# A change to a kernel

A Trainium2 kernel in raw Bass for eight cores. Each change is traced through the code before it is run; then its result is given, and at the end why.

## The inputs

From the reference program:

~~~python
D_MODEL = 1024
BATCH = 1
SEQ = 1024
DEPTH = 1
EPS = 1e-6
CONV_DIM = 512
CONV_WIDTH = 31
NSA_HEADS = 8
NSA_KV_HEADS = 2
HEAD_DIM = 64
NSA_GROUP = NSA_HEADS // NSA_KV_HEADS
NSA_Q_DIM = NSA_HEADS * HEAD_DIM
NSA_KV_DIM = NSA_KV_HEADS * HEAD_DIM
CMP_LEN = 32
CMP_STRIDE = 16
CMP_HIDDEN = 128
SEL_BLOCK = 64
SEL_TOPK = 16
WINDOW = 512
Q_BLOCK = 128
FORCE_SCORE = 1e4
LRU_DIM = 512
LRU_HEADS = 8
LRU_BLOCK = LRU_DIM // LRU_HEADS
LRU_CONV_WIDTH = 4
LRU_C = 8.0
FFN_DIM = ((-(-8 * D_MODEL // 3)) + 255) // 256 * 256
IN_SIZES = [2 * CONV_DIM, NSA_Q_DIM, 6 * NSA_KV_DIM, 3 * NSA_HEADS, LRU_DIM, LRU_DIM]
IN_DIM = sum(IN_SIZES)
IN_SPLITS = [int(v) for v in np.cumsum(IN_SIZES)[:-1]]
N_BRANCH = 3
kernel_name = "hybrid_conv_nsa_rglru_adaln"
~~~

The reference program's inputs, by name, type and shape, before any split over the cores:

~~~text
x: float32 [1, 1024, 1024]
c: float32 [1, 1024]
w_mod: float32 [1, 1024, 6144]
b_mod: float32 [1, 6144]
norm_mix: float32 [1, 1024]
norm_ffn: float32 [1, 1024]
w_in: float32 [1, 1024, 3352]
conv_w_dw: float32 [1, 31, 512]
conv_b_dw: float32 [1, 512]
conv_ln_g: float32 [1, 512]
conv_ln_b: float32 [1, 512]
conv_w_out: float32 [1, 512, 1024]
nsa_pe_k: float32 [1, 32, 64]
nsa_w_ck1: float32 [1, 2048, 128]
nsa_w_ck2: float32 [1, 128, 64]
nsa_pe_v: float32 [1, 32, 64]
nsa_w_cv1: float32 [1, 2048, 128]
nsa_w_cv2: float32 [1, 128, 64]
nsa_w_out: float32 [1, 512, 1024]
lru_w_conv: float32 [1, 4, 512]
lru_b_conv: float32 [1, 512]
lru_w_a: float32 [1, 8, 64, 64]
lru_b_a: float32 [1, 512]
lru_w_x: float32 [1, 8, 64, 64]
lru_b_x: float32 [1, 512]
lru_lam: float32 [1, 512]
lru_w_out: float32 [1, 512, 1024]
w_merge: float32 [1, 1024, 3072]
b_merge: float32 [1, 3072]
w_out: float32 [1, 1024, 1024]
w_ffn_in: float32 [1, 1024, 5632]
w_ffn_out: float32 [1, 2816, 1024]
final_norm: float32 [1024]
~~~

## The kernel

This version passes the check below. Parts that the changes do not touch are left out, as marked.

~~~python
from contextlib import ExitStack
import numpy as np
import concourse.bass as bass
from concourse import mybir
F32 = mybir.dt.float32
F32R = mybir.dt.float32r
ALU = mybir.AluOpType
ACT = mybir.ActivationFunctionType
NCORES = 8
P = 128
S = 1024
D = 1024
KT = D // P
NB = S // P
OWN = S - P
HW = 512
# ... lines 17 to 19 left out
TAPS = 31
HALO = TAPS - 1
NCV = P + HALO
LTAPS = 4
HD = 64
HEADS = 8
GROUP = 4
CMP_LEN, CMP_STRIDE = 32, 16
NL = CMP_LEN // 2
NCMP = (S - CMP_LEN) // CMP_STRIDE + 1
WIN = 512
KW = WIN + P
# ... lines 32 to 38 left out
C_KV = C_Q + HEADS * HD
# ... lines 40 to 44 left out
COL = {}
_n = 0
for _name, _len in (("valid", NB), ("keep", NB), ("b_sc0", KT), ("b_sh0", KT), ("norm_mix", KT), ("b_sc2", KT),
                    ("b_sh2", KT), ("b_g1", KT), ("b_g2", KT), ("norm_ffn", KT), ("conv_b", CC), ("ln_g", CC), ("ln_b", CC), ("lru_b", CC),
                    ("lru_ba", CC), ("lru_bx", CC), ("lam", CC), ("conv_w", CC * TAPS), ("lru_w", CC * LTAPS),
                    ("pe_k", NL), ("pe_v", NL)):
    COL[_name] = (_n, _len)
    _n += _len
# ... lines 53 to 61 stand in the diff
UNITS += [f"wo{h}{k}" for h in range(2) for k in QK]
for _i in range(NF + 2):
    if _i < NF:
        UNITS += [f"fi{_i}{k}" for k in QK]
    if _i >= 2:
        UNITS += [f"fo{_i - 2}{f}" for f in range(2)]
AT = {name: u for u, name in enumerate(UNITS)}
WHOLE = ("w1", "mod", "g", "a", "lg", "q", "out_", "wo")
SPLIT = [u for u, name in enumerate(UNITS) if not name.startswith(WHOLE)]
PE_USED = np.cumsum([not name.startswith("mod") for name in UNITS]).tolist()
# ... lines 72 to 74 left out
    slot, before, count, last = {}, {}, {}, {}
# ... lines 76 to 86 left out
        last[i] = u
    return slot, before, count
RAW_SLOT, RAW_BEFORE, RAW_COUNT = slots(range(len(UNITS)), NRL, NRLX, True)
HI_SLOT, HI_BEFORE, _ = slots(SPLIT, NHI, NHIX, False)
MOD_REST = (("sc2", 4), ("sh2", 3), ("g1", 2), ("g2", 5))
NMP = 3
def build(nc):
    def dram(name, shape, kind="ExternalInput"):
        return nc.dram_tensor(name, shape, F32, kind=kind).ap()
    x_d = dram("x", [S, D])
# ... lines 97 to 108 left out
    with ctx:
# ... lines 110 to 114 left out
        flat = PS[:].rearrange("p b n -> p (b n)")
        HH = at("HH", [P, KT, S], F32R, 0)
        HL = at("HL", [P, KT, S], F32R, 32)
# ... lines 118 to 132 left out
        RA = at("RA", [P, S], F32, 152)
        RI = at("RI", [P, S], F32, 156)
        VST = at("VST", [P, S], F32, 166.5)
        VWT = at("VWT", [P, KW], F32, 170.5)
        V = at("V", [P, NB + KW // P, P], F32, 173)
        ST = at("ST", [P, NL, NCMP], F32, 179.5)
        ST2 = at("ST2", [P, NL, 2 * NCMP + 1], F32, 183.5)
# ... lines 140 to 144 left out
        CVI = at("CVI", [P, CC, NCV], F32, 128)
        CACC = at("CACC", [P, CC, P], F32, 130.5)
        HS = at("HS", [P, CC, P], F32, 201.25)
        OWNW = at("OWNW", [P, KT, NCV], F32, 116)
# ... lines 149 to 153 left out
        KALL = at("KALL", [P, S + KW], F32, 160)
# ... lines 155 to 163 left out
        MP = [at(f"MP{i}", [P, D], F32, kb) for i, kb in enumerate((42.5, 46.5, 145))]
        DIAG = [at("DIAG1", [P, KT, P], F32, 50.5), at("DIAG2", [P, KT, P], F32, 54.5)]
# ... lines 166 to 168 left out
        CSQ = at("CSQ", [P, CC, P], F32, 142)
# ... lines 170 to 185 left out
        CO = 203.25
        IDENT = at("IDENT", [P, P], F32, CO)
# ... lines 188 to 196 left out
        def col(name, i=0, n=1):
            a = COL[name][0] + i
            return COLS[:, a:a + n]
# ... lines 200 to 205 left out
        ROWOK, CB, QSC = sm(72, 1), sm(73, 2), sm(76, 4)
        NM, DEN, RR = [sm(80, 3), sm(83, 3)], [sm(86, 3), sm(89, 3)], [sm(92, 3), sm(95, 3)]
        GSC2, GSH2 = sm(100, 8), sm(108, 8)
        NEGB = sm(116, 8)
        SQ2 = sm(124, 4)
        GCOL = [sm(40, 8), sm(48, 8)]
# ... lines 212 to 226 left out
        mp_loaded = [sem(f"mp_loaded{i}") for i in range(NMP)]
        wax_loaded = [sem(f"wax_loaded{i}") for i in range(2)]
        class Chain:
            def __init__(c, eng, sm_):
                c.eng, c.s, c.n = eng, sm_, 0
            def link(c, ins):
                c.n += 1
                ins.then_inc(c.s, 1)
                c.eng.wait_ge(c.s, c.n)
        def unit_used(name):
            return s["w_mm"], PE_USED[AT[name]]
        def slot_free(eng, name, before):
            u = AT[name]
            if u in before:
                last = UNITS[before[u]]
                if last.startswith("mod"):
                    eng.wait_ge(s["mp_used"], KT * int(last[3]) + int(last[4]) + 1)
                else:
                    eng.wait_ge(*unit_used(last))
            elif u >= AT["fi00"]:
                eng.wait_ge(*unit_used("out_nsa11"))
        def raw(name):
            i = RAW_SLOT[AT[name]]
            return RAWU[:, i, :] if i < NRL else RAWX[:, i - NRL, :]
# ... lines 251 to 256 left out
        def wait_raw(eng, name):
            eng.wait_ge(raw_loaded[RAW_SLOT[AT[name]]], 16 * RAW_COUNT[AT[name]])
        def make_hi(act, name):
            wait_raw(act, name)
            slot_free(act, name, HI_BEFORE)
            act.activation(high_half(name), raw(name), ACT.Copy).then_inc(s["w_hi"], 1)
        def make_low(dve, name):
            u = AT[name]
            dve.wait_ge(s["w_hi"], SPLIT.index(u) + 1)
            dve.tensor_tensor(low_half(name), raw(name), high_half(name).bitcast(F32),
# ... lines 267 to 275 left out
        def positions(half):
            return slice(half * HW, (half + 1) * HW)
        def x_banks(i):
            b = 2 * ((i + 3) % 4)
            return flat[:, HW * b:HW * (b + 2)].rearrange("p (k n) -> p k n", k=KT)
        NST = HEADS
        TILES = [(0, k, P * k) for k in range(NB)] + [(1, k, S + P * k) for k in range(KW // P)] + [(2, 0, S + KW)]
# ... lines 283 to 285 left out
        for u in range(NST):
# ... lines 287 to 292 left out
        OI[NST - 1] = _t
        FILL = [[("gate", "lru", 0)], [("gate", "lru", 1)], [("gate", "conv", 0)], [("gate", "conv", 1)],
                [("gate", "nsa", 0)], [("gate", "nsa", 1)],
                [("out", "lru", 0), ("out", "lru", 1)], [("out", "conv", 0), ("out", "conv", 1)]]
        FILL_AT = {}
        for step in FILL:
            for job in step:
                FILL_AT[job] = len(FILL_AT)
# ... lines 301 to 311 stand in the diff
            sp.dma_start(COLS[:], cols_d).then_inc(s["cols_loaded"], 16)
            x_t = x_d.rearrange("(t p) d -> t p d", p=P)
            def load_x(i):
                if i >= 4:
                    sp.wait_ge(x_loaded[i % 4], 16 * (i // 4))
                sp.dma_start(X[:, i, :], x_t[i]).then_inc(x_loaded[i % 4], 16)
            def load_mod0(n):
                if n >= NWM:
                    sp.wait_ge(s["wm_used"], n - NWM + 1)
                if n >= 4:
                    sp.wait_ge(wm_loaded[n % 4], 16 * (n // 4))
                sp.dma_start(WM[:, n % NWM], mod0_d[n // 2, n % 2]).then_inc(wm_loaded[n % 4], 16)
            def load_unit(name):
                slot_free(sp, name, RAW_BEFORE)
                src = modr_d[int(name[3]), int(name[4])] if name.startswith("mod") else units_d[PE_USED[AT[name]] - 1]
                sp.dma_start(raw(name), src).then_inc(raw_loaded[RAW_SLOT[AT[name]]], 16)
            def load_wax(c):
                if c >= 2:
# ... lines 330 to 338 stand in the diff
            def load_b_merge(n):
                if n:
                    sp.wait_ge(s["fill_used"], FILL_AT["gate", BRANCH[n - 1], 1] + 1)
                else:
                    sp.wait_ge(*unit_used("a3"))
                    sp.wait_ge(s["own_ready"], 1)
                sp.dma_start(BM[:], bmerge_d[n].partition_broadcast(P)).then_inc(s["bm_loaded"], 16)
            sp.dma_start(CROW[0:1, :], c_d.unsqueeze(0)).then_inc(s["c_loaded"], 16)
            for i in range(NB):
                load_x(i)
            load_unit("lx0")
            for k in range(KT):
                if k and k % 2 == 0:
                    load_unit(f"lx{k // 2}")
                load_mod0(2 * k)
                load_mod0(2 * k + 1)
            sp.dma_start(W2[:].rearrange("p a b -> p (a b)"), w2_d).then_inc(s["w2_loaded"], 16)
            load_wax(0)
            load_wax(1)
            for u in range(AT["kc"], AT["q0"]):
                load_unit(UNITS[u])
                if UNITS[u] in ("w1k1", "g1"):
                    load_wax(2 + (UNITS[u] == "g1"))
            sp.wait_ge(s["vt_mm"], 2)
            sp.dma_start(WG[:].rearrange("p k n -> p (k n)"), wgate_d).then_inc(s["wg_loaded"], 16)
            for k in QK:
                load_unit(f"q{k}")
            sp.wait_ge(*unit_used("a3"))
            sp.wait_ge(s["own_ready"], 1)
            load_b_merge(0)
            fill_units = UNITS[AT["gate_lru00"]:AT["out_nsa00"]]
            for name in fill_units[0:8]:
# ... lines 371 to 381 stand in the diff
                    load_b_merge((u + 1) // 2)
            sp.wait_ge(s["att_mx"], NST)
            sp.dma_start(XO[:], x_t[NB - 1]).then_inc(s["xo_loaded"], 16)
            for u in range(AT["wo00"], len(UNITS)):
                load_unit(UNITS[u])
            sp.wait_ge(*unit_used("wo13"))
            sp.dma_start(FNB[:], fnorm_d.partition_broadcast(P)).then_inc(s["fn_loaded"], 16)
            for h in range(2):
                sp.wait_ge(s["fin_row"], h + 1)
                sp.dma_start(out_d[:, h * HW:(h + 1) * HW], OUTR[:, h * HW:(h + 1) * HW]).then_inc(s["out_stored"], 16)
            sp.wait_ge(s["out_stored"], 32)
        @block.gpsimd
        def _(pool):
            step = Chain(pool, s["const_step"])
            step.link(pool.memset(IDENT[:], 0.0))
            pool.affine_select(out=IDENT[:], in_=IDENT[:], compare_op=ALU.not_equal, fill=1.0, base=0,
# ... lines 398 to 402 left out
            for j in range(GROUP):
                for g in range(2):
                    made.link(pool.memset(QSC[g * HD:(g + 1) * HD, j:j + 1], HD ** -0.5 / SLOPES[4 * g + j]))
# ... lines 406 to 408 left out
            for o, n, b in ((BS[:], [[1, S]], -OWN), (BW[:], [[1, KW]], -WIN), (BC[:, 0:NCMP], [[CMP_STRIDE, NCMP]], CMP_LEN - 1 - OWN)):
# ... lines 410 to 415 left out
        def _(act):
            hi = lambda name: make_hi(act, name)
# ... lines 418 to 425 left out
            def turned_x(i):
                act.wait_ge(s["xt_mm"], i + 1)
                act.activation(XT[:, :, i * P:(i + 1) * P], x_banks(i), ACT.Copy).then_inc(s["xt_out_act"], 1)
# ... lines 429 to 451 left out
            for k in range(1, KT):
# ... lines 453 to 455 left out
                modulate(k, slice(0, S), 2)
            hi("kc")
            hi("vc")
# ... lines 459 to 461 left out
            for c in range(CC):
                if c < CC - 1:
                    act.wait_ge(s["lx_mm"], c + 1)
                else:
                    act.wait_ge(*unit_used("lx3"))
                for half in range(2):
                    last = act.activation(LXT[:, c, positions(half)], PS[:, c + 4 * half, :], ACT.Copy)
                last.then_inc(s["lx_out"], 1)
            def put(dst, bank, n, done, out):
                act.wait_ge(*done)
                act.activation(dst, flat[:, HW * bank:HW * bank + n], ACT.Copy).then_inc(s[out], 1)
            def put_window(dst, done, out):
                act.wait_ge(*done)
                act.activation(dst.rearrange("p (h n) -> p h n", h=2), PS[:, 4:6, 0:KW // 2], ACT.Copy).then_inc(s[out], 1)
            def lru_r(c):
                act.wait_ge(s["r_mm"], c + 1)
                if c == 0:
                    act.wait_ge(s["halved"], 1)
                if c:
                    act.wait_ge(s["lru_done"], c)
                act.activation(RA[:], PS[:, 6:8, :], ACT.Tanh, bias=col("lru_ba", c), scale=0.5).then_inc(s["r_out"], 1)
            def lru_i(c):
                act.wait_ge(s["i_mm"], c + 1)
                act.activation(RI[:], PS[:, 6:8, :], ACT.Tanh, bias=col("lru_bx", c), scale=0.5).then_inc(s["i_out"], 1)
                act.wait_ge(s["r_out"], c + 1)
                act.wait_ge(s["sp_ready"], 2)
                act.activation(LXT[:, c, :], RA[:], ACT.Tanh, bias=SP4[:, c:c + 1], scale=SP4[:, c:c + 1]).then_inc(s["lru_tanh"], 1)
                act.activation(RA[:], RA[:], ACT.Exp, bias=NSP4[:, c:c + 1], scale=NSP4[:, c:c + 1]).then_inc(s["lru_exp"], 1)
# ... lines 490 to 495 stand in the diff
                    o = 1 - g
                    act.dma_start(ST2[o * HD:(o + 1) * HD, :, g * NCMP:(g + 1) * NCMP], ST[g * HD:(g + 1) * HD]).then_inc(s["st_crossed"], 16)
            def hidden(a):
                b = 2 * a
                act.wait_ge(*unit_used("w1" + "kv"[a] + "1"))
                act.activation(CB[:, a:a + 1], PS[:, b, 2 * NCMP:2 * NCMP + 1], ACT.Copy).then_inc(s["cb_ready"], 1)
                act.wait_ge(s["cb_ready"], a + 1)
                if a:
                    act.wait_ge(s["cout_mm"], 1)
                act.activation(HID[:], PS[:, b, 0:2 * NCMP].rearrange("p (g n) -> p g n", g=2), ACT.Gelu_apprx_tanh,
                               bias=CB[:, a:a + 1]).then_inc(s["hid_ready"], 1)
            def gate_sigmoid(n):
                act.wait_ge(*unit_used(f"g{2 * n + 1}"))
                if n == 0:
                    act.wait_ge(s["vw_out"], 1)
                a = (0, 5)[n] * HW
                act.activation(SG[:, 2 * n:2 * n + 2, :].rearrange("p c n -> p (c n)"), flat[:, a:a + 2 * NCV], ACT.Tanh, scale=0.5).then_inc(s["g_out"], 1)
            def keep_v(n):
                act.wait_ge(s["vt_mm"], n + 1)
                if n == 0:
                    act.activation(V[:, 0:NB, :], PS[:, 4:6, :], ACT.Copy).then_inc(s["vt_out"], 1)
# ... lines 517 to 548 stand in the diff
            lru_root(3)
            gate_sigmoid(1)
            act.wait_ge(*unit_used("a3"))
            act.wait_ge(s["own_ready"], 1)
            put(LGTOK[:], 0, HW, unit_used("lg3"), "lg_out")
            act.wait_ge(s["lru_done"], CC)
            act.activation(KH[:], KALL[:], ACT.Copy).then_inc(s["att_hi"], 1)
            act.wait_ge(s["lgt_mm"], 1)
            act.activation(LGG[:].rearrange("p a b -> p (a b)"), PS[:, 4, :], ACT.Gelu_apprx_tanh).then_inc(s["lg_gelu"], 1)
            put(QTOK[:], 2, HW, unit_used("q3"), "q_out")
# ... lines 559 to 562 left out
            for j in range(GROUP):
                act.activation(QS[:, j, :], PS[:, 1, j * P:(j + 1) * P], ACT.Copy, scale=QSC[:, j:j + 1]).then_inc(s["qs_ready"], 1)
            act.wait_ge(s["cv_ready"], 2)
            for heads in Q_PARTS:
                act.wait_ge(s["qs_ready"], heads.stop)
                js = slice(heads.start, heads.stop)
                act.activation(QH[:, js], QS[:, js], ACT.Copy).then_inc(s["att_hi"], 1)
            def exps(u):
                j, g = divmod(u, 2)
                b, slope = u % 2, SLOPES[4 * g + j]
                act.wait_ge(s["att_mx"], u + 1)
                for n, (a, e) in enumerate(((0, S), (S, S + KW), (S + KW, S + KW + NCMP))):
                    act.activation(PB[:, b, a:e], PB[:, b, a:e], ACT.Exp, bias=NM[b][:, n:n + 1], scale=slope,
                                   accum_out=DEN[b][:, n:n + 1]).then_inc(s["att_ex"], 1)
            def turned_p(u, k):
# ... lines 578 to 582 left out
                act.activation(PT[:, q % 2, 0:n, :].rearrange("p a b -> p (a b)"),
                               PS[:, 4 + TI[u, k] % 2, 0:n * P], ACT.Copy).then_inc(s["att_ev"], 1)
            def turned_o(u):
                act.wait_ge(s["att_tg"], OI[u] + 1)
                act.activation(YN[:, u // 2, :], PS[:, 4 + OI[u] % 2, 0:P], ACT.Copy).then_inc(s["att_ev"], 1)
# ... lines 588 to 592 left out
            for u in range(NST):
                turned_p(u, 0)
                turned_p(u, 1)
                if u == 5:
                    act.wait_ge(s["small_used"], SMALL_AT["sum",] + 1)
# ... lines 598 to 614 left out
            act.activation(G1B[:], PS[:, 2:4, :], ACT.Copy, scale=0.5).then_inc(s["g1_ready"], 1)
            turned_o(NST - 1)
            act.wait_ge(s["att_pg"], NG * NST)
            act.wait_ge(s["g2_mm"], 1)
            act.activation(G2B[:], PS[:, 0:2, :], ACT.Copy).then_inc(s["g2_ready"], 1)
            for h in range(2):
                act.wait_ge(s["mt_mm"], h + 1)
                act.activation(MT[:, 4 * h:4 * h + 4, :].rearrange("p a b -> p (a b)"), PS[:, 2 + h, :], ACT.Copy).then_inc(s["m_out"], 1)
# ... lines 623 to 631 left out
            for k in range(KT):
                if k % 4 == 0:
                    act.wait_ge(s["x2t_mm"], k // 4 + 1)
                act.activation(HT2[:, k, :], PS[:, 4 + k // 4, (k % 4) * P:(k % 4 + 1) * P], ACT.Identity,
                               bias=GSH2[:, k:k + 1], scale=GSC2[:, k:k + 1]).then_inc(s["h2_plain"], 1)
                if k % 2 == 1:
                    act.wait_ge(s["h2_plain"], k + 1)
                    act.activation(H2H[:, k - 1:k + 1, :], HT2[:, k - 1:k + 1, :], ACT.Copy).then_inc(s["h2_hi"], 1)
            for k in QK:
                hi(f"fi1{k}")
            def silu(i):
                act.wait_ge(*unit_used(f"fi{i}3"))
# ... lines 644 to 646 left out
            def f_high(i):
                act.wait_ge(s["ft_mm"], i + 1)
                if i >= 2:
                    act.wait_ge(*unit_used(f"fo{i - 2}1"))
                act.activation(FH[:, i % 2].rearrange("p a b -> p (a b)"), PS[:, 2 + i % 2, 0:FB], ACT.Copy).then_inc(s["f_hi"], 1)
# ... lines 652 to 668 left out
        def _(pe):
# ... lines 670 to 680 left out
            def lx_products(c, k, half):
                wh, wl = halves(f"lx{k // 2}", 2)
                for n, (w, h) in enumerate(((wh, HH), (wl, HH), (wh, HL))):
                    ins = pe.matmul(PS[:, c + 4 * half, :], w[:, k % 2, c * P:(c + 1) * P], h[:, k, positions(half)],
# ... lines 685 to 694 left out
            for k in range(KT - 1):
                wait_unit(pe, f"lx{k // 2}")
# ... lines 697 to 724 left out
            def lru_gate(a, c):
                if a == 0:
                    pe.wait_ge(wax_loaded[c % 2], 16 * (c // 2 + 1))
                    if c == 0:
                        pe.wait_ge(s["lx_out"], CC)
                    else:
                        pe.wait_ge(s["i_out"], c)
                    pe.wait_ge(s["xr_ready"], c + 1)
                else:
                    pe.wait_ge(s["r_out"], c + 1)
                for half in range(2):
                    last = pe.matmul(PS[:, 6 + half, :], WAX[:, c % 2, a, :], XR[:, c % 2, half * HW:(half + 1) * HW], start=True, stop=True)
                last.then_inc(s["i_mm" if a else "r_mm"], 1)
            def compress_in(a):
                names = [f"w1{'kv'[a]}{i}" for i in range(2)]
                w = [raw(name).rearrange("p (l n) -> p l n", l=NL // 2) for name in names]
                for name in names:
                    wait_raw(pe, name)
                pe.wait_ge(s["st_ready"], 5 * a + 5)
                pe.wait_ge(s["st_crossed"], 32 * a + 32)
                for l in range(NL):
                    last = pe.matmul(PS[:, 2 * a, 0:2 * NCMP + 1], w[l // 8][:, l % 8, :], ST2[:, l, :],
                                     start=(l == 0), stop=(l == NL - 1))
                    if l % 8 == 7:
                        last.then_inc(s["w_mm"], 1)
            def compress_out(a):
                pe.wait_ge(s["hid_ready"], a + 1)
                if a == 0:
                    pe.wait_ge(s["w2_loaded"], 16)
                for g in range(2):
                    if a == 0:
                        last = pe.matmul(PS[g * HD:(g + 1) * HD, 1, P:P + NCMP], W2[:, 0, :], HID[:, g, :], start=True, stop=True)
                    else:
                        last = pe.matmul(PS[0:NCMP, 3, P + g * HD:P + (g + 1) * HD], HID[:, g, :], W2[:, 1, :], start=True, stop=True)
                last.then_inc(s["cout_mm"], 1)
            def conv_pair(kind, n, bank):
                for h in range(2):
                    name = f"{kind}{2 * n + h}"
                    wait_raw(pe, name)
                    w = raw(name).rearrange("p (k n) -> p k n", k=KT)
                    a = HW * bank + NCV * h
                    for k in range(KT):
                        last = pe.matmul(flat[:, a:a + NCV], w[:, k, :], OWNW[:, k, :], start=(k == 0), stop=(k == KT - 1))
                    last.then_inc(s["w_mm"], 1)
            pe.wait_ge(s["lx_out"], 2)
            chan("kc", full(0))
            lru_gate(0, 0)
            chan("vc", full(2))
            lru_gate(1, 0)
            chan("ks", full(4))
            lru_gate(0, 1)
# ... lines 776 to 791 stand in the diff
            last.then_inc(s["vt_mm"], 1)
            pe.wait_ge(s["kvc_ready"], 1)
            conv_pair("a", 0, 1)
            lru_gate(0, 3)
            compress_in(1)
            pe.wait_ge(s["vt_out"], 1)
            for k in range(KW // P):
                last = pe.transpose(PS[:, 4 + k // 4, (k % 4) * P:(k % 4 + 1) * P], VWT[:, k * P:(k + 1) * P], IDENT[:])
            last.then_inc(s["vt_mm"], 1)
            lru_gate(1, 3)
            compress_out(1)
# ... lines 803 to 805 left out
            def rows(out, parts, ha, hb, a=0, e=None):
                terms = []
                for (wh, wl), ks, cols in parts:
                    for i, k in enumerate(ks):
# ... lines 810 to 816 left out
            every = slice(0, HW)
            def by_two(out, name, ha, hb, n):
                wait_unit(pe, f"{name}{n}")
                parts = [(halves(f"{name}{i}", 2), (2 * i, 2 * i + 1), every) for i in QK]
                rows(out, parts, ha, hb, 6 * n, 6 * n + 6).then_inc(s["w_mm"], 1)
            def whole_two(out, name, h, n, nk, first=0):
                wait_raw(pe, f"{name}{n}")
                w = raw(f"{name}{n}").rearrange("p (k n) -> p k n", k=2)
# ... lines 825 to 828 left out
            pe.wait_ge(s["own_ready"], 1)
# ... lines 830 to 850 left out
            def scores(u):
# ... lines 852 to 864 left out
                pe.matmul(PS[:, 3, P:P + NCMP], q, KC[r, 0:NCMP], start=True, stop=True).then_inc(s["att_sc"], 1)
# ... lines 866 to 885 left out
            def turn_o(u):
                pe.wait_ge(s["att_ev"], OI[u] - 1)
                pe.wait_ge(s["att_oo"], u + 1)
                pe.transpose(PS[:, 4 + OI[u] % 2, 0:P], OT[:, (u // 2) % 2, :], IDENT[:]).then_inc(s["att_tg"], 1)
# ... lines 890 to 907 left out
            def small(u):
                pe.wait_ge(s["att_mx"], u + 2)
                for job in SMALL[u]:
# ... lines 911 to 915 left out
                    src = CACC if kind == "sum" else CSQ
# ... lines 917 to 919 left out
            def spread(v, bank, mm):
                pe.wait_ge(s["g_diag"], v + 1)
# ... lines 922 to 960 left out
            pe.wait_ge(s["att_mx"], NST)
# ... lines 962 to 964 left out
            pe.wait_ge(s["att_oo"], NST)
            pe.wait_ge(s["fill_used"], len(FILL_AT))
            pe.wait_ge(s["att_ev"], OI[NST - 1] + 1)
# ... lines 968 to 1027 left out
        def _(dve):
            main = Chain(dve, s["dve_step"])
            link = main.link
            low = lambda name: make_low(dve, name)
            dve.wait_ge(s["cols_loaded"], 16)
            for name in ("b_sc0", "b_sc2"):
                link(dve.tensor_scalar(col(name, 0, KT), col(name, 0, KT), 1.0, None, ALU.add))
            for name in ("lru_ba", "lru_bx", "ln_g", "ln_b"):
                link(dve.tensor_scalar(col(name, 0, CC), col(name, 0, CC), 0.5, None, ALU.mult))
            dve.sem_inc(s["halved"], 1)
            def mean_recip(src, tmp, recip):
                link(dve.tensor_scalar(tmp, src, 1.0 / D, EPS, ALU.mult, ALU.add))
# ... lines 1040 to 1046 left out
            def dot_c(w, out, bias):
                return dve.tensor_tensor_reduce(w, w, CROW[:], 1.0, bias, ALU.mult, ALU.add, out)
            def mod0_dot(n):
# ... lines 1050 to 1052 left out
                    dve.wait_ge(s["c_out"], 1)
                out, bias = (GSC0, "b_sc0") if n % 2 else (GSH0, "b_sh0")
                dot_c(WM[:, n % NWM], out[:, k:k + 1], col(bias, k)).then_inc(s["wm_used"], 1)
            def mod0_finish(k):
                dve.wait_ge(s["wm_used"], 2 * k + 2)
                sc = GSC0[:, k:k + 1]
                dve.tensor_tensor(sc, sc, col("norm_mix", k), ALU.mult).then_inc(s["gsc_ready"], 1)
            def h_low(k, ps, n, inc):
# ... lines 1061 to 1066 stand in the diff
            for i in range(NB):
                root_x(i)
                if i == 0:
                    dve.wait_ge(s["c_mm"], 1)
                    dve.tensor_copy(CROW[:], PS[:, 4:6, :].rearrange("p b n -> p (b n)")).then_inc(s["c_out"], 1)
                if i:
                    scale_x(i - 1)
                if i >= 2 and i % 2 == 0:
# ... lines 1075 to 1079 left out
            low("lx0")
# ... lines 1081 to 1086 left out
            for k in range(1, KT):
                if k < KT - 1:
                    mod0_dot(2 * k + 2)
                h_low(k, slice(0, S), 2 * k + 2, 2)
                if k < KT - 1:
                    mod0_dot(2 * k + 3)
                    mod0_finish(k + 1)
                    if k % 2:
# ... lines 1095 to 1100 stand in the diff
            link(dve.tensor_scalar(NEGB, col("valid", 0, NB), -1.0, -NEG, ALU.add, ALU.mult))
            dve.wait_ge(s["lam_exp"], 1)
            e, z, z2, p = SPT[2], SPT[3], SPT[4], SPT[5]
            link(dve.tensor_scalar(z, e, 2.0, None, ALU.add))
            link(dve.reciprocal(z, z))
            link(dve.tensor_tensor(z, z, e, ALU.mult))
            link(dve.tensor_tensor(z2, z, z, ALU.mult))
            link(dve.tensor_scalar(p, z2, 1.0 / 19, None, ALU.mult))
            for n in range(17, 1, -2):
                link(dve.scalar_tensor_tensor(p, p, 1.0 / n, z2, ALU.add, ALU.mult))
            link(dve.scalar_tensor_tensor(p, p, 1.0, z, ALU.add, ALU.mult))
            link(dve.tensor_scalar(z, SPT[0], 0.0, None, ALU.max))
            link(dve.scalar_tensor_tensor(p, p, 2.0, z, ALU.mult, ALU.add))
# ... lines 1114 to 1117 left out
            def lru_conv(c):
# ... lines 1119 to 1121 left out
                xr_chain.link(dve.tensor_tensor(tail, tail, col("valid", 0, NB).unsqueeze(2).to_broadcast([P, NB, LTAPS - 1]), ALU.mult))
                w = lambda n: col("lru_w", c * LTAPS + n)
                xr_chain.link(dve.tensor_scalar(xr, x0, w(LTAPS - 1), col("lru_b", c), ALU.mult, ALU.add))
                for sh in range(1, LTAPS):
                    ins = dve.scalar_tensor_tensor(xr[:, sh:S], x0[:, 0:S - sh], w(LTAPS - 1 - sh), xr[:, sh:S], ALU.mult, ALU.add)
                    if sh < LTAPS - 1:
                        xr_chain.link(ins)
                    else:
                        ins.then_inc(s["xr_ready"], 1)
                        dve.wait_ge(s["xr_ready"], c + 1)
            lru_chain = Chain(dve, s["lru_step"])
            def lru_scan(c, between=None):
                lk = lru_chain.link
                x0, xr = LXT[:, c, :], XR[:, c % 2, :]
                dve.wait_ge(s["i_out"], c + 1)
                lk(dve.scalar_tensor_tensor(RI[:], RI[:], 1.0, xr, ALU.add, ALU.mult))
                dve.wait_ge(s["lru_exp"], c + 1)
                lk(dve.tensor_tensor(xr, RA[:], RA[:], ALU.mult))
                dve.scalar_tensor_tensor(x0, xr, 1.0, x0, ALU.add, ALU.mult).then_inc(s["lru_v"], 1)
                first = RA[:].rearrange("p (b t) -> p b t", t=P)[:, :, 0]
                lk(dve.tensor_tensor(first, first, col("keep", 0, NB), ALU.mult))
                if between:
                    between()
                dve.wait_ge(s["lru_sqrt"], c + 1)
                lk(dve.tensor_tensor(RI[:], RI[:], x0, ALU.mult))
                lk(dve.tensor_tensor_scan(xr, RA[:], RI[:], 0.0, ALU.mult, ALU.add))
                dve.tensor_copy(HS[:, c, :], xr[:, OWN:S]).then_inc(s["lru_done"], 1)
            def stage(a):
                if a:
# ... lines 1151 to 1163 stand in the diff
                dve.wait_ge(s["g_out"], n + 1)
                a = (1, 4)[n] * HW
                src = flat[:, a:a + 2 * NCV].rearrange("p (c n) -> p c n", c=2)
                dst = CVI[:, 2 * n:2 * n + 2, :]
                dve.scalar_tensor_tensor(dst, SG[:, 2 * n:2 * n + 2, :], 1.0, src, ALU.add, ALU.mult).then_inc(s["cv_ready"], 1)
                dve.wait_ge(s["cv_ready"], n + 1)
                dve.tensor_scalar(dst[:, :, HALO:], dst[:, :, HALO:], 0.5, None, ALU.mult).then_inc(s["cv_masked"], 1)
                dve.tensor_scalar(dst[:, :, 0:HALO], dst[:, :, 0:HALO], col("valid", NB - 2), 0.5, ALU.mult, ALU.mult).then_inc(s["cv_masked"], 1)
                dve.wait_ge(s["cv_masked"], 2 * n + 2)
            def taps(pair, a, e):
                for t in range(a, e):
                    for i in range(2):
                        n, c = 2 * (pair * TAPS + t) + i, 2 * pair + i
                        src, w = CVI[:, c, t:t + P], col("conv_w", c * TAPS + t)
                        if t == 0:
                            ins = dve.tensor_scalar(CACC[:, c, :], src, w, col("conv_b", c), ALU.mult, ALU.add)
                        else:
# ... lines 1181 to 1216 stand in the diff
            bc = BC[:, 0:8 * (NB - 1)].rearrange("p (b t) -> p b t", t=8)
            dve.tensor_tensor(bs, bs, NEGB.unsqueeze(2).to_broadcast([P, NB, P]), ALU.add)
            dve.tensor_tensor(bw, bw, NEGB[:, NB - KW // P:].unsqueeze(2).to_broadcast([P, KW // P, P]), ALU.add)
# ... lines 1220 to 1239 stand in the diff
                dve.wait_ge(s["att_hi"], part + 2)
                js = slice(Q_PARTS[part].start, Q_PARTS[part].stop)
                dve.tensor_tensor(QL[:, js], QS[:, js], QH[:, js].bitcast(F32), ALU.subtract).then_inc(s["att_lo"], 1)
            taps(0, 22, 24)
            q_low(0)
            taps(0, 24, TAPS)
            att = Chain(dve, s["att_step"])
            dve.wait_ge(s["gate_out"], 1)
            att.link(dve.tensor_scalar(GT[:], GT[:], 0.5, 0.5, ALU.mult, ALU.add))
            def maxima(u):
                j, g = divmod(u, 2)
# ... lines 1251 to 1254 left out
                for n, (o, ps, bias) in enumerate((
                        (PB[:, b, 0:S], flat[:, 0:S], BS[:]),
                        (PB[:, b, S:S + KW], flat[:, S:S + KW], BW[:]),
                        (PB[:, b, S + KW:S + KW + NCMP], PS[:, 3, P:P + NCMP], BC[:, 0:NCMP]))):
                    dve.tensor_tensor_reduce(o, ps, bias, 1.0, -3e38, ALU.add, ALU.max, NM[b][:, n:n + 1]).then_inc(s["att_mxd"], 1)
                dve.wait_ge(s["att_mxd"], 3 * u + 3)
                dve.tensor_scalar(NM[b], NM[b], -SLOPES[4 * g + j], None, ALU.mult).then_inc(s["att_mx"], 1)
            def weights(u):
                j, g = divmod(u, 2)
# ... lines 1264 to 1268 left out
            def outputs(u):
                j, g = divmod(u, 2)
# ... lines 1271 to 1277 left out
                dve.scalar_tensor_tensor(o, PS[:, 6, 2 * HD:3 * HD], r[:, 2:3], o, ALU.mult, ALU.add).then_inc(s["att_oo"], 1)
# ... lines 1279 to 1291 left out
            def used(job):
                kind = job[0]
                if kind == "gate":
                    dve.wait_ge(*unit_used(f"gate_{job[1]}{job[2]}3"))
                else:
                    dve.wait_ge(*unit_used(f"out_{job[1]}{job[2]}1"))
                if kind == "gate":
# ... lines 1299 to 1301 left out
                    dve.tensor_tensor(GM[:, n, cs], PS[:, 7, :], BM[:, cs], ALU.add).then_inc(s["fill_used"], 1)
# ... lines 1303 to 1319 left out
            for u in range(NST):
# ... lines 1321 to 1326 left out
                if u == 7:
                    dve.wait_ge(s["ln_tanh"], 1)
                    dve.scalar_tensor_tensor(CACC[:], CSQ[:], 1.0, CACC[:], ALU.add, ALU.mult).then_inc(s["ln_silu"], 1)
                if u < 4:
                    taps(1, TAPS_FIRST + u * TAPS_STEP, TAPS_FIRST + (u + 1) * TAPS_STEP)
                if u == 6:
                    dve.wait_ge(s["ln_rstd"], 1)
                    link(dve.tensor_tensor(CACC[:], CACC[:], RS[:].unsqueeze(1).to_broadcast([P, CC, P]), ALU.mult))
                    for c in range(CC):
                        dve.tensor_scalar(CACC[:, c, :], CACC[:, c, :], col("ln_g", c), col("ln_b", c), ALU.mult, ALU.add).then_inc(s["ln_norm"], 1)
# ... lines 1337 to 1348 left out
            for h in range(2):
                dve.wait_ge(*unit_used(f"out_nsa{h}1"))
# ... lines 1351 to 1355 left out
            for h in range(2):
                cs = slice(h * HW, (h + 1) * HW)
                dve.wait_ge(*unit_used(f"wo{h}3"))
                link(dve.tensor_tensor(X1[:, cs], PS[:, 4 + h, :], G1B[:, cs], ALU.mult))
                dve.tensor_tensor(X1[:, cs], X1[:, cs], XO[:, cs], ALU.add).then_inc(s["x1_ready"], 1)
# ... lines 1361 to 1367 left out
            for n in QK:
                ks = slice(2 * n, 2 * n + 2)
                dve.wait_ge(s["h2_hi"], n + 1)
                dve.tensor_tensor(H2L[:, ks, :], HT2[:, ks, :], H2H[:, ks, :].bitcast(F32), ALU.subtract).then_inc(s["h2_lo"], 1)
# ... lines 1372 to 1393 left out
            for h in range(2):
                cs = slice(h * HW, (h + 1) * HW)
                dve.wait_ge(*unit_used(f"fo{NF - 1}{h}"))
                link(dve.tensor_tensor(OUTR[:, cs], PS[:, 6 + h, :], G2B[:, cs], ALU.mult))
                dve.tensor_tensor(X1[:, cs], X1[:, cs], OUTR[:, cs], ALU.add).then_inc(s["fin_ready"], 1)
# ... lines 1399 to 1469 left out
    for core in range(NCORES):
# ... lines 1471 to 1487 left out
~~~

## The check

Each version is built for the chip and then run in the instruction-level simulator with its race detector on. The run must end, and the outputs must be finite and agree with the reference within bounds. A version can fail by a data race, a semaphore race, a deadlock, NaN or inf, wrong values, a read of memory that it has not written, or a refusal by the build. The simulator fills memory that was never written with NaN and refuses most reads of bytes that still belong to an earlier tile.

## Change 1, to the kernel above

~~~diff
--- before.py
+++ after.py
@@ -53,9 +53,12 @@
 NCOL = _n
 UW = 1024
 QK = range(4)
-UNITS = [f"lx{k}" for k in QK] + ["kc", "vc", "mod00", "mod01", "ks", "mod02", "mod03", "vs", "mod04", "mod05"]
-UNITS += ["w1k0", "w1k1", "kw", "vw", "mod06", "mod07", "g0", "g1", "a0", "a1"]
-UNITS += ["w1v0", "w1v1", "g2", "g3", "a2", "a3"]
+NRV = 3
+def mods(a, e):
+    return [f"mod{n // KT}{n % KT}" for n in range(a, e)]
+UNITS = [f"lx{k}" for k in QK] + ["kc", "vc"] + mods(0, 2) + ["ks", "vs"] + mods(2, 6) + ["kw", "vw"] + mods(6, 10)
+UNITS += ["w1k0", "w1k1"] + mods(10, 14) + ["g0", "g1", "a0", "a1"] + mods(14, 17) + ["w1v0", "w1v1"] + mods(17, 20)
+UNITS += ["g2", "g3", "a2", "a3"] + mods(20, 24)
 UNITS += [f"lg{k}" for k in QK] + [f"q{k}" for k in QK]
 UNITS += [f"gate_{b}{h}{k}" for b in BRANCH for h in range(2) for k in QK]
 UNITS += [f"out_{b}{h}{k}" for b in BRANCH for h in range(2) for k in range(2)]
@@ -301,11 +304,18 @@
         SMALL = {4: [("sum",)], 5: [("var",)]}
         SMALL_AT = {job: n for n, u in enumerate(SMALL) for job in SMALL[u]}
         SMALL_COL = {job: 3 * HW + P * (2 + i) for u in SMALL for i, job in enumerate(SMALL[u])}
-        MOD_ROWS = [2, 3, 3, 3, 5, 5, 2, 1]
-        ROWS_LATE = [1, 1, 1, 1, 2, 2, 1, 1]
-        MOD_STEP = [[divmod(KT + sum(MOD_ROWS[:u]) + i, KT) for i in range(n)] for u, n in enumerate(MOD_ROWS)]
+        MOD_ROWS = [1] * NST
+        ROWS_LATE = [0, 0, 0, 1, 1, 1, 1, 1]
+        MOD_STEP = [[divmod(NRV * KT + sum(MOD_ROWS[:u]) + i, KT) for i in range(n)] for u, n in enumerate(MOD_ROWS)]
         TAPS_FIRST = 7
         TAPS_STEP = (TAPS - TAPS_FIRST) // 4
+        def stage_head(copy, a, g):
+            r = slice(g * HD, (g + 1) * HD)
+            src = flat[r, 2 * HW * a:2 * HW * a + S].rearrange("p (c l o) -> p o l c", o=2, l=NL // 2)
+            for o, dst in ((g, ST2[r, :, g * NCMP:(g + 1) * NCMP]), (1 - g, ST[r])):
+                for h in range(2):
+                    ins = copy(dst[:, h * NL // 2:(h + 1) * NL // 2, :], src[:, o, :, h:h + NCMP])
+                ins.then_inc(s["st_ready"], 1)
         block = ctx.enter_context(nc.Block())
         @block.sync
         def _(sp):
@@ -330,9 +340,9 @@
                     sp.wait_ge(s["i_mm"], c - 1)
                 sp.dma_start(WAX[:, c % 2].rearrange("p a b -> p (a b)"), wax_d[c]).then_inc(wax_loaded[c % 2], 16)
             def load_mod_row(v, r):
-                n = KT * (v - 1) + r
+                n = KT * (v - NRV) + r
                 if n >= NMP:
-                    sp.wait_ge(s["mp_used"], KT + n - NMP + 1)
+                    sp.wait_ge(s["mp_used"], NRV * KT + n - NMP + 1)
                 else:
                     sp.wait_ge(s["lru_done"], CC)
                 sp.dma_start(MP[n % NMP][:], modr_d[v, r]).then_inc(mp_loaded[n % NMP], 16)
@@ -371,11 +381,10 @@
                 load_unit(name)
             for u in range(NST):
                 names = fill_units[4 * (u + 2):4 * (u + 3)] or [f"out_nsa{h}{k}" for h in range(2) for k in range(2)][:4 * (7 - u)]
-                for n, (v, k) in enumerate(MOD_STEP[u]):
+                for name in names[0:2]:
+                    load_unit(name)
+                for v, k in MOD_STEP[u]:
                     load_mod_row(v, k)
-                    if n == 1:
-                        for name in names[0:2]:
-                            load_unit(name)
                 for name in names[2:]:
                     load_unit(name)
                 if u in (1, 3):
@@ -490,6 +499,9 @@
             def lru_root(c):
                 act.wait_ge(s["lru_v"], c + 1)
                 act.activation(LXT[:, c, :], LXT[:, c, :], ACT.Sqrt, scale=0.25).then_inc(s["lru_sqrt"], 1)
+            def stage(a):
+                act.wait_ge(*unit_used("w1k1" if a else "kc"))
+                stage_head(lambda dst, src: act.activation(dst, src, ACT.Copy), a, 1)
             def cross(a):
                 act.wait_ge(s["st_ready"], 5 * a + 5)
                 for g in range(2):
@@ -517,32 +529,34 @@
                 else:
                     act.activation(V[:, NB:, :].rearrange("p k n -> p (k n)"), flat[:, 4 * HW:4 * HW + KW], ACT.Copy).then_inc(s["vt_out"], 1)
             hi("ks")
+            hi("vs")
+            stage(0)
             lru_r(0)
-            hi("vs")
             cross(0)
+            hi("kw")
             lru_i(0)
+            hi("vw")
+            lru_root(0)
             put(KALL[:, 0:S], 4, S, unit_used("ks"), "ks_out")
-            lru_root(0)
-            hi("kw")
-            hi("vw")
             lru_r(1)
             put(VST[:], 4, S, unit_used("vs"), "vs_out")
             lru_i(1)
+            lru_root(1)
+            put_window(KALL[:, S:], unit_used("kw"), "kw_out")
+            lru_r(2)
             hidden(0)
-            put_window(KALL[:, S:], unit_used("kw"), "kw_out")
+            stage(1)
+            put_window(VWT[:], unit_used("vw"), "vw_out")
+            cross(1)
+            lru_i(2)
             act.wait_ge(s["cout_mm"], 1)
             act.activation(KC[:, 0:NCMP], PS[:, 1, P:P + NCMP], ACT.Copy).then_inc(s["kvc_ready"], 1)
-            lru_root(1)
-            lru_r(2)
-            cross(1)
-            put_window(VWT[:], unit_used("vw"), "vw_out")
-            lru_i(2)
+            lru_root(2)
             keep_v(0)
             gate_sigmoid(0)
-            lru_root(2)
             lru_r(3)
+            keep_v(1)
             hidden(1)
-            keep_v(1)
             lru_i(3)
             act.wait_ge(s["cout_mm"], 2)
             act.activation(VC[0:NCMP, :], PS[0:NCMP, 3, P:2 * P], ACT.Copy).then_inc(s["kvc_ready"], 1)
@@ -776,16 +790,16 @@
             pe.wait_ge(s["ks_out"], 1)
             chan("vs", full(4))
             lru_gate(1, 1)
-            compress_in(0)
             pe.wait_ge(s["vs_out"], 1)
             chan("kw", windowed(4))
             lru_gate(0, 2)
-            compress_out(0)
+            compress_in(0)
             pe.wait_ge(s["kw_out"], 1)
             chan("vw", windowed(4))
+            compress_out(0)
+            lru_gate(1, 2)
             pe.wait_ge(s["own_ready"], 1)
             conv_pair("g", 0, 0)
-            lru_gate(1, 2)
             pe.wait_ge(s["vw_out"], 1)
             for k in range(NB):
                 last = pe.transpose(PS[:, 4 + k // 4, (k % 4) * P:(k % 4 + 1) * P], VST[:, k * P:(k + 1) * P], IDENT[:])
@@ -1061,6 +1075,26 @@
                 dve.wait_ge(s["h_hi"], n)
                 dve.wait_ge(s["h_plain"], n)
                 dve.tensor_tensor(HL[:, k, ps], HPL[:, k, ps], HH[:, k, ps].bitcast(F32), ALU.subtract).then_inc(s["h_lo"], inc)
+            def mod_row(v, k):
+                n = KT * v + k
+                if v < NRV:
+                    w = raw(f"mod{v}{k}")
+                    wait_raw(dve, f"mod{v}{k}")
+                else:
+                    i = n - NRV * KT
+                    w = MP[i % NMP][:]
+                    dve.wait_ge(mp_loaded[i % NMP], 16 * (i // NMP + 1))
+                out, bias = ((GSC2, "b_sc2"), (GSH2, "b_sh2"), (GCOL[0], "b_g1"), (GCOL[1], "b_g2"))[v]
+                dot_c(w, out[:, k:k + 1], col(bias, k)).then_inc(s["mp_used"], 1)
+                if v == NRV and k == KT - 1:
+                    spread_diagonal(1)
+            def spread_diagonal(n):
+                dve.wait_ge(s["mp_used"], KT * (n + 3))
+                dve.tensor_tensor(DIAG[n][:], IDENT[:].unsqueeze(1).to_broadcast([P, KT, P]),
+                                  GCOL[n].unsqueeze(2).to_broadcast([P, KT, P]), ALU.mult).then_inc(s["g_diag"], 1)
+            def mod_rows(first, last):
+                for n in range(first, last):
+                    mod_row(*divmod(n, KT))
             def root_x(i):
                 dve.wait_ge(s["x_sq"], i + 1)
                 mean_recip(SSQ[:, i:i + 1], RTMP[:, i:i + 1], "x_recip")
@@ -1095,6 +1129,7 @@
                         low(f"lx{(k + 1) // 2}")
             low("kc")
             low("vc")
+            mod_rows(0, 2)
             lam = col("lam", 0, CC)
             link(dve.tensor_scalar(SPT[0], lam, -1.0, None, ALU.mult))
             dve.tensor_tensor(SPT[1], lam, SPT[0], ALU.max).then_inc(s["lam_abs"], 1)
@@ -1151,13 +1186,7 @@
                     dve.wait_ge(*unit_used("w1k1"))
                 else:
                     dve.wait_ge(*unit_used("kc"))
-                for g in range(2):
-                    r = slice(g * HD, (g + 1) * HD)
-                    src = flat[r, 2 * HW * a:2 * HW * a + S].rearrange("p (c l o) -> p o l c", o=2, l=NL // 2)
-                    for o, dst in ((g, ST2[r, :, g * NCMP:(g + 1) * NCMP]), (1 - g, ST[r])):
-                        for h in range(2):
-                            ins = dve.tensor_copy(dst[:, h * NL // 2:(h + 1) * NL // 2, :], src[:, o, :, h:h + NCMP])
-                        ins.then_inc(s["st_ready"], 1)
+                stage_head(dve.tensor_copy, a, 0)
                 dve.tensor_copy(ST2[:, :, 2 * NCMP], col("pe_" + "kv"[a], 0, NL)).then_inc(s["st_ready"], 1)
             def conv_values(n):
                 dve.wait_ge(*unit_used(f"a{2 * n + 1}"))
@@ -1181,36 +1210,17 @@
                             dve.wait_ge(s["conv_step"], n - 1)
                             ins = dve.scalar_tensor_tensor(CACC[:, c, :], src, w, CACC[:, c, :], ALU.mult, ALU.add)
                         ins.then_inc(s["conv_step"], 1)
-            def mod_row(v, k):
-                n = KT * v + k
-                if v == 0:
-                    w = raw(f"mod{v}{k}")
-                    wait_raw(dve, f"mod{v}{k}")
-                else:
-                    i = n - KT
-                    w = MP[i % NMP][:]
-                    dve.wait_ge(mp_loaded[i % NMP], 16 * (i // NMP + 1))
-                out, bias = ((GSC2, "b_sc2"), (GSH2, "b_sh2"), (GCOL[0], "b_g1"), (GCOL[1], "b_g2"))[v]
-                dot_c(w, out[:, k:k + 1], col(bias, k)).then_inc(s["mp_used"], 1)
-                if v >= 2 and k == KT - 1:
-                    spread_diagonal(v - 2)
-            def spread_diagonal(n):
-                dve.wait_ge(s["mp_used"], KT * (n + 3))
-                dve.tensor_tensor(DIAG[n][:], IDENT[:].unsqueeze(1).to_broadcast([P, KT, P]),
-                                  GCOL[n].unsqueeze(2).to_broadcast([P, KT, P]), ALU.mult).then_inc(s["g_diag"], 1)
-            def mod_rows(v, first, last):
-                for k in range(first, last):
-                    mod_row(v, k)
             def ffn_scale():
                 dve.wait_ge(s["mp_used"], KT)
                 link(dve.tensor_tensor(GSC2, GSC2, col("norm_ffn", 0, KT), ALU.mult))
-            dve.tensor_tensor(OWNW[:], HH[:, :, OWN - HALO:S].bitcast(F32), HL[:, :, OWN - HALO:S].bitcast(F32), ALU.add).then_inc(s["own_ready"], 1)
             lru_conv(0)
             low("ks")
             lru_conv(1)
             low("vs")
             stage(0)
-            mod_rows(0, 0, 4)
+            mod_rows(2, 6)
+            dve.tensor_tensor(OWNW[:], HH[:, :, OWN - HALO:S].bitcast(F32), HL[:, :, OWN - HALO:S].bitcast(F32), ALU.add).then_inc(s["own_ready"], 1)
+            low("kw")
             dve.wait_ge(s["table_made"], 1)
             bs = BS[:].rearrange("p (b t) -> p b t", t=P)
             bw = BW[:].rearrange("p (b t) -> p b t", t=P)
@@ -1220,20 +1230,23 @@
             link(dve.tensor_tensor(bc, bc, NEGB[:, 0:NB - 1].unsqueeze(2).to_broadcast([P, NB - 1, 8]), ALU.add))
             dve.wait_ge(s["const_set"], 11)
             link(dve.tensor_tensor(ROWOK, ROWOK, col("valid", NB - 2), ALU.max))
-            def window_lows():
-                low("kw")
-                low("vw")
-            lru_scan(0, window_lows)
+            lru_scan(0, lambda: low("vw"))
             lru_conv(2)
-            mod_rows(0, 4, 8)
-            lru_scan(1, lambda: stage(1))
+            mod_rows(6, 10)
+            lru_scan(1, lambda: mod_rows(10, 12))
             lru_conv(3)
             ffn_scale()
-            lru_scan(2, lambda: conv_values(0))
+            stage(1)
+            mod_rows(12, 14)
+            lru_scan(2, lambda: mod_rows(14, 17))
+            conv_values(0)
+            lru_scan(3, lambda: mod_rows(17, 20))
             taps(0, 0, 8)
-            lru_scan(3, lambda: taps(0, 8, 14))
             conv_values(1)
-            taps(0, 14, 22)
+            mod_rows(20, 24)
+            taps(0, 8, 22)
+            dve.wait_ge(*unit_used("vw"))
+            spread_diagonal(0)
             dve.wait_ge(s["att_hi"], 1)
             dve.tensor_tensor(KL[:], KALL[:], KH[:].bitcast(F32), ALU.subtract).then_inc(s["att_lo"], 1)
             def q_low(part):
~~~

### Trace

1. The hunks, in order.
 - UNITS is reordered and 24 mod rows go into raw slots. This alters the AT, PE_USED, RAW_SLOT and HI_SLOT tables.
 - MOD_ROWS, ROWS_LATE and MOD_STEP shrink to eight rows of vector 3. `stage_head` is shared by two engines (PSUM banks 0-3, ST, ST2, `st_ready`).
 - `load_mod_row` renumbers its MP slots and `mp_used` waits.
 - In the attention loop, names[0:2] are loaded before the mod row.
 - ACT gains `stage` and reorders its evacuations.
 - PE moves `compress_in(0)`, `compress_out(0)` and `lru_gate(1, 2)`.
 - DVE moves `mod_row`, `own_ready`, `stage(1)`, the lows and `spread_diagonal(0)`.

2. `stage_head`. Does splitting it break the count of 5? DVE adds 2 for g=0 plus 1 for the pe column, and ACT adds 2 for g=1, so 5 per `a`. DVE partitions are 0-63 and ACT's 64-127, which are different quadrants. The Trainium skill's PSUM page lets two engines use different quadrants of one bank at once. Could increments of stage(1) meet the wait for 5? Both stage(1) calls wait on `unit_used("w1k1")`, and `compress_in(0)` itself waits for `st_ready` 5 and `st_crossed` 32. Both engines may read PSUM and write SBUF. This closes.

3. Mod rows. Row n=24+i lands in MP[i%3]. For i=0..2 the wait is `lru_done` 4. For i=3 it is `mp_used` 24+3-3+1=25, which is row 24 done; for i=7 it is 29, row 28. `mp_loaded` waits are 16*(i//3+1): 16, 32 for i=3, 48 for i=7. These agree. `ffn_scale` waits for 8, after rows 0-7. `spread_diagonal(0)` waits for 24 and `spread_diagonal(1)` for 32, and `g_diag` rises in that order.

4. GCOL[0] is now written from row 16, inside `lru_scan(2)`. Other names at sm(40..47) are in omitted lines, so no verdict rests on them. The consumer of ROWS_LATE is omitted too.

5. `own_ready` moves after rows 2-5. Does PE stall forever? PE now waits for it just before `conv_pair("g", 0, 0)`. Rows 2-5 need only SP loads that stand before kw in UNITS, and OWNW reads HH and HL before `spread_diagonal(0)`, which DVE reaches only behind the `w_mm` wait in `conv_values(0)`, raised by PE after its wait for `own_ready`. No cycle shows.

6. The counter `w_mm` is the delicate place. `unit_used(name)` returns `s["w_mm"], PE_USED[AT[name]]`. That is a position in UNITS, so PE must finish units in UNITS order. The old UNITS had vs, w1k0, w1k1, kw, vw, and old PE ran vs, compress_in(0), kw, vw: equal.

7. New UNITS without mods: lx0-3 are 1-4, kc 5, vc 6, ks 7, vs 8, kw 9, vw 10, w1k0 11, w1k1 12, g0 13, g1 14. New PE order: `chan("kw", windowed(4))`, `lru_gate(0, 2)`, `compress_in(0)`, wait `kw_out`, `chan("vw", windowed(4))`. `compress_in` increments at l=7 and l=15. So the true counts are kw 9, w1k0 10, w1k1 11, vw 12. The body of `chan` is omitted, but `unit_used("kw")` and the others require one increment for each channel unit. The totals agree again at 12, so g0 onward is right.

8. Who is hurt by vw being counted at 10?
 - ACT `put_window(VWT[:], unit_used("vw"), "vw_out")` comes after `hidden(0)`, which waits for 12, now truly vw done. Ordered.
 - DVE's wait before `spread_diagonal(0)` follows `conv_values(0)`, which waits for a1 at 16. Ordered.
 - w1k1 at 12 is only late: `hidden(0)` then needs vw, whose `kw_out` ACT issues earlier. No cycle.
 - SP remains: `slot_free(sp, name, RAW_BEFORE)` executes `eng.wait_ge(*unit_used(last))`. For the successor of vw in its raw slot this is `w_mm` 10, met after the first eight matmuls of w1k0.

9. Does PE still read that slot then? vw is split. ACT writes `high_half(name)` in a HI slot and DVE writes `low_half(name)` from `raw(name)`. There are slot tables for RAW and HI and none for low halves, and RAW slots of split units are held until PE use. The low half therefore appears to live in the raw slot, though `low_half` itself is among the omitted lines. Then `chan("vw")` reads those bytes after `w_mm` 11 and a `kw_out` wait.

10. Does another wait order SP after vw? vw is index 15 in UNITS: lx 0-3, kc 4, vc 5, two mods, ks 8, vs 9, four mods, kw 14, vw 15. After it come mod06, mod07, mod10, mod11 at 16-19, w1k0 20, w1k1 21, four mods 22-25, g0 26, g1 27, a0 28, a1 29. The slot rule and NRL are omitted. With eight rotating slots, as a trial, the successor is index 23; with twelve, index 27. Waits of earlier loads name still earlier tenants: kw at 9, or mod rows consumed before vw. `load_wax(2)` waits for `i_mm` 1 and `load_wax(3)` for `i_mm` 2, both before kw on PE. None follows `chan("vw")`.

11. Is the overlap only formal? At count 10 PE still has eight matmuls, the `kw_out` wait and all of vw to do, while SP may start the 4 KiB-per-partition DMA. Nothing orders the DMA write with the PE read. DVE's own read in `low("vw")` is safe: `lru_gate(0, 2)` waits for `xr_ready` 3, and `lru_conv(2)` follows `lru_scan(0)`.

12. Remaining PSUM places. Bank 0: `conv_pair("g", 0, 0)` follows `compress_out(0)`, which waited for `hid_ready`. Bank 1: `conv_pair("a", 0, 1)` follows `kvc_ready`. Banks 4 and 5: each `chan` or transpose waits for `ks_out`, `vs_out`, `kw_out`, `vw_out` or `vt_out`. Banks 2 and 3 wait for `st_ready` 10. `keep_v(1)` before `hidden(1)` suits PE's order: compress_in(1), second transposes, `lru_gate(1, 3)`.

13. Weighing. The mismatch of kw, w1k0, w1k1, vw against UNITS kw, vw, w1k0, w1k1 is certain. Its consequence, a refill of vw's raw slot unordered with the reads of `chan("vw")`, depends on omitted slot lines but is likely under any rotation. Wrong values would follow the same overwrite, but a race detector meets the unordered pair first. The forecast is a data race between an SP load and the PE.

Verdict before the run: it fails with a data race (chance of passing: 12 in 100).

### Result

The version failed with a data race.

~~~text
RaceCondition: Single-core race (core 0)
READ(LOU_52) without proper synchronization with prior op WRITE(RAWU_51) that updates raw_loaded6 to 48, but this READ only waited on raw_loaded6 >= 32. The prior op is SDMA packets on HWDGE queue of SP (qSPDynamicHW) engines 0,1,2,3,4,5,6,7,8,9,10,11,12,13,14,15 (#54 on engine 0).
Prior Instruction I-230 :  SP DMACopy wait:S[w_mm]>=10 out=[dt.float32@RAWU_51_set+6144:[[9216, 128], [1, 1024]]] in=[dt.float32@mod_rest_set+1572864:[[1024, 128], [1, 1024]]] queue=qSPDynamicHW mode=Copy oob_is_err=True cce_op=AluOpType.bypass single_packet=False ant_dge_precooked=True  update:S[raw_loaded6]+=16
Current Instruction I-1881 :  PE Matmult out=[dt.float32@PS_set+2048:[[4096, 128], [1, 320]]] in=[dt.float32r@HH_49_set+384:[[8192, 128], [1, 320]], dt.float32r@LOU_52_set+6144:[[9216, 128], [1, 128]]] start_tensor_calc=False stop_tensor_calc=False tile_size=(128, 128) tile_position=(0, 0) 
~~~

## Trying a fix

Step 8 found it: the write `I-230` waits `w_mm>=10`, vw's place. Source offset 1572864 is row 12, `mod14`, slot 6 (offset 6144). `I-1881` is `chan("vw")` reading `LOU_52`, after load 32 of `raw_loaded6`, not 48. PE order must match UNITS; moving `compress_in(0)` suffices.

~~~diff
--- before.py
+++ after.py
@@ -794,7 +794,7 @@
             chan("kw", windowed(4))
             lru_gate(0, 2)
-            compress_in(0)
             pe.wait_ge(s["kw_out"], 1)
             chan("vw", windowed(4))
+            compress_in(0)
             compress_out(0)
             lru_gate(1, 2)
~~~

PE now finishes kw 9, vw 10, w1k0 11, w1k1 12, as `PE_USED` says, so the refill with `mod14` follows every vw matmul. `kw_out` comes before `hidden(0)` on ACT, and needs no compress result, so no cycle shows. `compress_in(0)` uses bank 0, while vw uses banks 4 and 5. The residual risk is a second fault hidden behind the first, in the left-out slot, address or attention lines, which the larger reordering may have disturbed. Chance of passing: 77 in 100.

The patched version passed the check.

The pass confirms that with `compress_in(0)` behind `chan("vw")` no second fault shows; the patched version was not run on a chip. The patch cures the fault by making PE's order that of `UNITS`, and adds no wait. It gives up `compress_in(0)` as PE work to do before the wait for `kw_out`, a small part of the change. The order in `UNITS` is the other place to mend.

## Why change 1 failed

`unit_used` turns a unit's place in `UNITS` into a count of the single counter `w_mm`, so a wait on a unit that PE finishes later than its place passes too early; PE's order matching `UNITS` excludes this, and the code sets this rule. Before the change both orders agreed.

A chip would be exposed too: the Trainium skill's page "Trainium Architecture — The Big Picture" calls unsynchronised access to one memory a real hazard, and the refill can overwrite weights before PE reads them.

The trace in hindsight. Steps 7 and 8 decided it and hold: the mismatched counts, and the SP wait on the slot that held `vw`.

The message settles two steps that rested on left-out lines. Step 9 inferred that the low half lives in the raw slot, and the clash of the two tensors at one offset bears it out. Step 10 tried eight and twelve rotating slots; the message's row of 9216 gives nine in `RAWU`, and the refill it names, `mod14`, is index 24. Step 12 is too broad in saying that each `chan` on banks 4 and 5 waits for one of the outputs it names: in the printed lines `chan("ks", full(4))` is ordered by the wait for `lx_out` in `lru_gate(0, 0)`, which the change leaves alone. Step 4's doubt about other names at `sm(40)` stays open in the printed lines, though the patched version keeps that use and passed.

To carry over. Where buffer release is a threshold on one counter derived from a list position, compare that list with the consuming engine's real completion order whenever either is reordered, and follow each mismatched threshold to every wait on it, refills included: one that passes late is safe unless it closes a cycle, and one that passes early needs another ordering.
